# A change to a kernel

A Trainium2 kernel in Tile. Each change is traced through the code before it is run; then its result is given, and at the end why.

## The inputs

From the reference program:

~~~python
D_MODEL = 1024
BATCH = 1
SEQ = 1024
DEPTH = 1
FOX_HEADS = 8
FOX_DIM = 64
FOX_W = FOX_HEADS * FOX_DIM
DSA_HEADS = 8
DSA_DIM = 64
DSA_W = DSA_HEADS * DSA_DIM
IDX_HEADS = 8
IDX_DIM = 64
TOPK_MAX = 256
D_FF = 2816
QB = 128
ALPHA = (2.0 * DEPTH) ** 0.25
BETA = (8.0 * DEPTH) ** -0.25
LN_EPS = 1e-5
NEG_INF = -1e30
IDX_SCALE = (IDX_HEADS ** -0.5) * (IDX_DIM ** -0.5)
IN_WIDTHS = (FOX_W, FOX_W, FOX_W, FOX_HEADS,
             DSA_W, DSA_W, DSA_W, IDX_HEADS * IDX_DIM, IDX_DIM, IDX_HEADS,
             D_MODEL, D_MODEL)
IN_SCALES = (1.0, 1.0, BETA, 1.0,
             1.0, 1.0, BETA, 1.0, 1.0, 1.0,
             1.0, 1.0)
N_IN = sum(IN_WIDTHS)
kernel_name = "fox_dsa_gated_hybrid_deepnorm"
_drawn_inputs = setup_inputs
def setup_inputs(seed: int = 0) -> dict:
    key = jax.random.key(seed)
    keys = jax.random.split(key, 32)
    f32 = jnp.float32
    def nrm(k, shape, fan_in, scale=1.0):
        return jax.random.normal(k, shape, f32) * (scale * fan_in ** -0.5)
    x = jax.random.normal(keys[0], (BATCH, SEQ, D_MODEL), f32)
    in_keys = jax.random.split(keys[1], len(IN_WIDTHS))
    w_in = jnp.concatenate(
        [nrm(kk, (DEPTH, D_MODEL, w), D_MODEL, s)
         for kk, w, s in zip(in_keys, IN_WIDTHS, IN_SCALES)], axis=-1)
    b_forget = jax.random.uniform(keys[2], (DEPTH, FOX_HEADS), f32, 1.0, 6.0)
    w_branch_a = nrm(keys[3], (DEPTH, FOX_W, D_MODEL), FOX_W)
    w_branch_b = nrm(keys[4], (DEPTH, DSA_W, D_MODEL), DSA_W)
    w_out = nrm(keys[5], (DEPTH, D_MODEL, D_MODEL), D_MODEL, BETA)
    ln1_g = 1.0 + 0.02 * jax.random.normal(keys[6], (DEPTH, D_MODEL), f32)
    ln1_b = 0.02 * jax.random.normal(keys[7], (DEPTH, D_MODEL), f32)
    w_ffn_in = nrm(keys[8], (DEPTH, D_MODEL, 2 * D_FF), D_MODEL, BETA)
    w_ffn_out = nrm(keys[9], (DEPTH, D_FF, D_MODEL), D_FF, BETA)
    ln2_g = 1.0 + 0.02 * jax.random.normal(keys[10], (DEPTH, D_MODEL), f32)
    ln2_b = 0.02 * jax.random.normal(keys[11], (DEPTH, D_MODEL), f32)
    return {"x": x, "w_in": w_in, "b_forget": b_forget,
            "w_branch_a": w_branch_a, "w_branch_b": w_branch_b, "w_out": w_out,
            "ln1_g": ln1_g, "ln1_b": ln1_b,
            "w_ffn_in": w_ffn_in, "w_ffn_out": w_ffn_out,
            "ln2_g": ln2_g, "ln2_b": ln2_b}
def setup_inputs(seed=0):
    import zlib
    import numpy as np
    out = dict(_drawn_inputs(seed))
    spreads = {}
    factors = {'ln1_g': 2.732, 'ln1_b': 2.854, 'ln2_g': 2.926, 'ln2_b': 2.83}
    for name, (base, spread) in spreads.items():
        noise = np.random.default_rng([zlib.crc32(name.encode()), seed]).standard_normal(out[name].shape)
        drawn = base * np.exp(spread * noise) if base else spread * noise
        out[name] = __import__('jax').numpy.asarray(drawn.astype(out[name].dtype))
    for name, factor in factors.items():
        out[name] = (out[name] * factor).astype(out[name].dtype)
    return out
~~~

## The kernel

This version passes the check below.

~~~python
from contextlib import ExitStack
from itertools import chain
import concourse.bass as bass
import concourse.tile as tile
from concourse import mybir
from concourse._compat import with_exitstack
F32 = mybir.dt.float32
F32R = mybir.dt.float32r
BF = mybir.dt.bfloat16
I32 = mybir.dt.int32
AF = mybir.ActivationFunctionType
OP = mybir.AluOpType
AX = mybir.AxisListType
PS = bass.MemoryType.PSUM
DR = bass.MemoryType.DRAM
L = 1024
D = 1024
KT = 8
H = 8
NB = 8
FC = 22
ALPHA = 2.0 ** 0.25
LN_EPS = 1e-5
NEG = -1e30
SENT = -3e38
BIG = 2.0 ** 100
TOPK = 256
IDXT = 7
LAG = 2
W = (1, 1, 1, 1)
PW = 512
BIS = ((7, 6, 5),)
IDX_SCALE = (8 ** -0.5) * (64 ** -0.5)
NMM, NT = 2, 2
AHEAD, LASTC, HURRY = 3, 8, 100
NG = (1, 1, 2, 2, 2, 2, 2, 4)
ORDER = (3, 0, 2, 1)
PHB, PLB = 3, 3
A1 = (1, 2, 2, 2)
VD, LEAD, KSEL = 4, 5, 31
C_FQ, C_FK, C_FV, C_DQ, C_DK, C_DV, C_IQ, C_GA, C_GB, C_MISC = 0, 4, 8, 12, 16, 20, 24, 28, 36, 44
@with_exitstack
def trunk_kernel(ctx: ExitStack, tc: tile.TileContext, xT, xn, wt, wbr, wout, wfi, wfo,
                 lnp, bf, alq, alk, out):
    nc = tc.nc
    te, dve, act, pool, sp = nc.tensor, nc.vector, nc.scalar, nc.gpsimd, nc.sync
    def open_pool(name, bufs=1, **kw):
        s = ExitStack()
        p = s.enter_context(tc.tile_pool(name=name, bufs=bufs, reuse_waits="tile", **kw))
        return p, s
    cst, _c = open_pool("cst")
    ctx.enter_context(_c)
    dram, _d = open_pool("dram", space=DR)
    ctx.enter_context(_d)
    wp, _w = open_pool("wp")
    ctx.enter_context(_w)
    xm, _x = open_pool("xm")
    def f(ap):
        return ap.bitcast(F32)
    jp = wp.tile([128, 128], I32, name="jp", tag="wraw", bufs=2)
    pool.iota(jp, pattern=[[1, 128]], base=0, channel_multiplier=-1)
    identf = cst.tile([128, 128], F32, name="identf")
    dve.tensor_scalar(identf, jp, 0.0, None, op0=OP.is_equal)
    identb = cst.tile([128, 128], BF, name="identb")
    dve.tensor_copy(identb, identf)
    cmask = cst.tile([128, 128], BF, name="cmask")
    dve.tensor_scalar(cmask, jp, 0.0, NEG, op0=OP.is_gt, op1=OP.mult)
    sgn = cst.tile([128, 6, 8], F32, name="sgn")
    wab = cst.tile([128, 6, 8], F32, name="wab")
    epsb = cst.tile([128, 1], F32, name="epsb")
    dve.memset(epsb, LN_EPS)
    def load_w(src, hi=None, lo=None):
        raw = wp.tile([128, 1024], F32, name="wraw", tag="wraw", bufs=2)
        sp.dma_start(raw, src)
        if hi is None:
            hi = wp.tile([128, 1024], F32R, name="whi", tag="whi", bufs=2)
            lo = wp.tile([128, 1024], F32R, name="wlo", tag="wlo", bufs=2)
        act.activation(hi, raw, AF.Copy)
        pool.tensor_tensor(lo, raw, f(hi), op=OP.subtract)
        return hi, lo
    def mm3(ps, terms, first=True, last=True):
        n = len(terms)
        for i, (ah, al, bh, bl) in enumerate(terms):
            te.matmul(ps, ah, bh, start=(first and i == 0), stop=False)
            te.matmul(ps, al, bh, start=False, stop=False)
            te.matmul(ps, ah, bl, start=False, stop=(last and i == n - 1))
    XH, XL = [], []
    for h in range(2):
        XH.append(xm.tile([128, KT, 512], F32R, name=f"xh{h}", tag="x", bufs=4))
        XL.append(xm.tile([128, KT, 512], F32R, name=f"xl{h}", tag="x", bufs=4))
    def proj_half(ps, w, half, m=128, c0=0, n=512):
        hi, lo = w
        mm3(ps, [(hi[:, k * 128:k * 128 + m], lo[:, k * 128:k * 128 + m],
                  XH[half][:, k, c0:c0 + n], XL[half][:, k, c0:c0 + n]) for k in range(KT)])
    psA, _psA = open_pool("psA", space=PS)
    def ps_mm():
        return psA.tile([128, 512], F32, name="mm", tag="mm", bufs=NMM)
    def ps_s(nch):
        return psA.tile([128, nch, 512], F32, name="S", tag=f"S{nch}", bufs=1)
    odr = [dram.tile([4, 128, L], F32, name=f"odr{b}") for b in range(2)]
    gdr = [dram.tile([8, 128, L], F32, name=f"gdr{b}") for b in range(2)]
    fbd = dram.tile([H, 8, L], F32, name="fbd")
    ald = dram.tile([H, 2, L], F32, name="ald")
    alkd = dram.tile([2, L], F32, name="alkd")
    ydr = [dram.tile([128, D], F32, name=f"ydr{t}") for t in range(NB)]
    PAIRS = FC // 2
    abd = [[dram.tile([128, 2, 512], F32, name=f"abd{p}_{j}") for j in range(PAIRS)] for p in range(8)]
    mk, _mk = open_pool("mk")
    SM = {i: mk.tile([128, 128 * (i + 1)], F32, name=f"sm{i}") for i in range(2, 8)}
    stk, _stk = open_pool("stk")
    idx, _idx = open_pool("idx")
    def load_raw(src):
        raw = wp.tile([128, 1024], F32, name="wraw", tag="wraw", bufs=2)
        sp.dma_start(raw, src)
        return raw
    def split_w(raw, eng):
        hi = wp.tile([128, 1024], F32R, name="whi", tag="whi", bufs=2)
        lo = wp.tile([128, 1024], F32R, name="wlo", tag="wlo", bufs=2)
        act.activation(hi, raw, AF.Copy)
        eng.tensor_tensor(lo, raw, f(hi), op=OP.subtract)
        return hi, lo
    rawm = load_raw(wt[C_MISC])
    for h in range(2):
        for k in range(KT):
            xr = idx.tile([128, 512], F32, name="xr", tag=("t4", "r")[k % 2], bufs=(4, 3)[k % 2])
            sp.dma_start(xr, xT[k][:, h * 512:h * 512 + 512])
            act.activation(XH[h][:, k, :], xr, AF.Copy)
            dve.tensor_tensor(XL[h][:, k, :], xr, f(XH[h][:, k, :]), op=OP.subtract)
            if h == 0 and k == 0:
                whm, wlm = split_w(rawm, dve)
        if h == 0:
            raw0 = load_raw(wt[C_IQ])
    ik1 = idx.tile([128, L], F32R, name="ik1")
    ik2 = idx.tile([128, L], F32R, name="ik2")
    iwT = idx.tile([8, L], F32, name="iwT", tag="t4", bufs=4)
    bft = cst.tile([128, 1], F32, name="bft")
    sp.dma_start(bft[32:40], bf)
    z = idx.tile([128, L], F32, name="z", tag="t4", bufs=4)
    for h in range(2):
        s = slice(h * 512, h * 512 + 512)
        ps = ps_mm()
        proj_half(ps, (whm, wlm), h)
        act.activation(ik1[64:128, s], ps[64:128], AF.Copy)
        dve.tensor_tensor(ik2[64:128, s], ps[64:128], f(ik1[64:128, s]), op=OP.subtract)
        act.activation(iwT[0:8, s], ps[0:8], AF.Copy, scale=IDX_SCALE)
        dve.tensor_scalar(z[32:40, s], ps[32:40], bft[32:40], None, op0=OP.add)
    sp.dma_start(f(ik1[0:64]), f(ik1[64:128]))
    sp.dma_start(f(ik2[0:64]), f(ik2[64:128]))
    pw = psA.tile([128, 6, 8], F32, name="pw", tag="T", bufs=NT)
    for b in range(6):
        te.transpose(pw[:, b, :], iwT[0:8, (b + 2) * 128:(b + 3) * 128], identf[0:8, 0:8])
    act.activation(wab, pw, AF.Abs)
    act.activation(sgn, pw, AF.Sign)
    R = slice(32, 40)
    def t4(name):
        return idx.tile([128, L], F32, name=name, tag="t4", bufs=4)
    e = t4("e")
    act.activation(e[R], z[R], AF.Abs)
    act.activation(e[R], e[R], AF.Exp, scale=-1.0)
    u = t4("u")
    dve.tensor_scalar(u[R], e[R], 1.0, None, op0=OP.add)
    ln = t4("ln")
    act.activation(ln[R], u[R], AF.Ln)
    dve.scalar_tensor_tensor(e[R], u[R], 1.0, e[R], op0=OP.subtract, op1=OP.subtract)
    act.activation(u[R], ln[R], AF.Exp, scale=-1.0)
    dve.tensor_tensor(e[R], e[R], u[R], op=OP.mult)
    dve.tensor_tensor(ln[R], ln[R], e[R], op=OP.subtract)
    dve.scalar_tensor_tensor(z[R], z[R], 0.0, ln[R], op0=OP.min, op1=OP.subtract)
    one = idx.tile([128, 128], F32, name="one")
    dve.memset(one, 1.0)
    cs = e
    for b in range(NB):
        s = slice(b * 128, b * 128 + 128)
        dve.tensor_tensor_scan(cs[R, s], one[R], z[R, s], 0.0, op0=OP.mult, op1=OP.add)
    tot = cst.tile([128, NB], F32, name="tot")
    off = cst.tile([128, NB], F32, name="off")
    dve.tensor_copy(tot[R], cs[R].rearrange("p (b t) -> p b t", b=NB)[:, :, 127])
    dve.tensor_tensor_scan(off[R], one[R, :NB], tot[R], 0.0, op0=OP.mult, op1=OP.add)
    dve.tensor_tensor(off[R], off[R], tot[R], op=OP.subtract)
    dve.tensor_tensor(cs[R].rearrange("p (b t) -> p b t", b=NB),
                      cs[R].rearrange("p (b t) -> p b t", b=NB),
                      off[R][:, :, None].to_broadcast([8, NB, 128]), op=OP.add)
    rr = [idx.tile([128, L], F32R, name=f"rr{i}", tag="t4", bufs=4) for i in range(2)]
    act.activation(rr[0][R], cs[R], AF.Copy)
    dve.tensor_tensor(rr[1][R], cs[R], f(rr[0][R]), op=OP.subtract)
    sp.dma_start(fbd[:, 0, :], f(rr[0][R]))
    sp.dma_start(fbd[:, 1, :], f(rr[1][R]))
    r2 = [idx.tile([128, L], F32R, name=f"r2{i}", tag="t4", bufs=4) for i in range(2)]
    for i in range(2):
        act.activation(r2[i][R], f(rr[i][R]), AF.Copy, scale=-1.0)
        sp.dma_start(fbd[:, 6 + i, :], f(r2[i][R]))
    on = idx.tile([128, L], F32R, name="on", tag="t4", bufs=4)
    act.activation(on[R], cs[R], AF.Copy, scale=0.0, bias=1.0)
    for r in (2, 3, 4, 5):
        sp.dma_start(fbd[:, r, :], f(on[R]))
    ar = idx.tile([128, L], F32, name="ar", tag="t4", bufs=4)
    sp.dma_start(ar[0:16], alq)
    sp.dma_start(ar[32:34], alk)
    arr = idx.tile([128, L], F32R, name="arr", tag="t4", bufs=4)
    act.activation(arr[0:16], ar[0:16], AF.Copy)
    act.activation(arr[32:34], ar[32:34], AF.Copy)
    sp.dma_start(ald.rearrange("h r t -> (h r) t"), f(arr[0:16]))
    sp.dma_start(alkd, f(arr[32:34]))
    for c in range(4):
        w = split_w(raw0, pool) if c == 0 else load_w(wt[C_IQ + c])
        iq = [idx.tile([128, 768], F32R, name="iq", tag="iq", bufs=4) for _ in range(2)]
        for q, (half, c0, n, d0) in enumerate(((0, 256, 256, 0), (1, 0, 512, 256))):
            ps = ps_mm()
            proj_half(ps[:, :n], w, half, c0=c0, n=n)
            for a in range(2):
                src = ps[a * 64:a * 64 + 64, :n]
                t = iq[a][:, d0:d0 + n]
                act.activation(t[0:64], src, AF.Copy)
                dve.tensor_tensor(t[64:128], src, f(t[0:64]), op=OP.subtract)
        for a in range(2):
            h = 2 * c + a
            for i in range(2, 8):
                n = 128 * (i + 1)
                nch = 1 if n <= 512 else 2
                m = n // nch
                if nch == 1 and i == 2:
                    S = [psA.tile([128, 512], F32, name="S", tag="O", bufs=1)]
                elif i == IDXT:
                    S = [psA.tile([128, 512], F32, name="S", tag="T", bufs=NT) for _ in range(2)]
                else:
                    S = [ps_s(nch)]
                lq = iq[a][:, (i - 2) * 128:(i - 1) * 128]
                r = idx.tile([128, L], F32, name="r", tag="r", bufs=3)
                rv = r[:, :n].rearrange("p (a b) -> p a b", a=nch)
                for x in range(nch):
                    o = S[x][:, :m] if len(S) == nch == 2 else (S[0][:, x, :m] if nch == 2 or i == 3 else S[0][:, :m])
                    te.matmul(o, lq, ik1[:, x * m:x * m + m], start=True, stop=False)
                    te.matmul(o, lq, ik2[:, x * m:x * m + m], start=False, stop=True)
                    if len(S) == nch:
                        act.activation(rv[:, x], o, AF.Relu, scale=wab[:, i - 2, h:h + 1])
                if len(S) < nch:
                    act.activation(rv, S[0][:, :, :m], AF.Relu, scale=wab[:, i - 2, h:h + 1])
                if h == 0:
                    dve.tensor_scalar(SM[i], r[:, :n], sgn[:, i - 2, h:h + 1], None, op0=OP.mult)
                else:
                    dve.scalar_tensor_tensor(SM[i], r[:, :n], sgn[:, i - 2, h:h + 1], SM[i],
                                             op0=OP.mult, op1=OP.add)
    for i in range(2, 8):
        dg = SM[i][:, i * 128:]
        pool.affine_select(dg, dg, pattern=[[-1, 128]], base=0, channel_multiplier=1,
                           compare_op=OP.is_ge, fill=NEG)
    _idx.close()
    def select_by_max(i):
        for _ in range(TOPK // 8):
            m8 = mk.tile([128, 8], F32, name="m8", tag="m8", bufs=2)
            dve.max(m8, SM[i])
            dve.match_replace(SM[i], m8, SM[i], SENT)
        dve.tensor_scalar(SM[i], SM[i], SENT, -BIG, op0=OP.not_equal, op1=OP.mult)
    def select_by_bisection(blocks, tag):
        nb = len(blocks)
        def st(n, dt=I32):
            return mk.tile([128, nb], dt, name=f"{n}{tag}")
        u, mp, nt, a, u1, v1, t = (st(n) for n in ("u", "mp", "nt", "a", "u1", "v1", "t"))
        s, thr, k = (st(n, F32) for n in ("s", "thr", "k"))
        for x, i in enumerate(blocks):
            dve.memset(thr[:, x:x + 1], float(2 * TOPK - 1 - 128 * (i + 1)))
        def count(bias):
            for x, i in enumerate(blocks):
                j = at.tile([128, L], BF, name="junk", tag="junk", bufs=1)
                act.activation(j[:, :128 * (i + 1)], SM[i], AF.Sign, bias=bias(x), accum_out=s[:, x:x + 1])
            dve.tensor_tensor(a, s, thr, op=OP.is_ge)
        count(lambda x: 0.0)
        dve.tensor_scalar(u, a, 31, None, op0=OP.logical_shift_left)
        dve.tensor_scalar(mp, a, 1, None, op0=OP.subtract)
        dve.tensor_scalar(mp, mp, 0x7FFFFFFF, None, op0=OP.bitwise_and)
        for b in range(30, -1, -1):
            dve.scalar_tensor_tensor(nt, u, 1 << b, mp, op0=OP.bitwise_or, op1=OP.bitwise_xor)
            count(lambda x: f(nt)[:, x:x + 1])
            dve.scalar_tensor_tensor(u, a, b, u, op0=OP.logical_shift_left, op1=OP.bitwise_or)
        dve.tensor_scalar(u1, u, 0xFFFF, None, op0=OP.bitwise_and)
        dve.tensor_scalar(u1, u1, 1, None, op0=OP.add)
        dve.tensor_scalar(t, u, 16, None, op0=OP.logical_shift_right)
        dve.tensor_scalar(v1, u1, 16, None, op0=OP.logical_shift_right)
        dve.tensor_tensor(t, t, v1, op=OP.add)
        dve.tensor_scalar(u1, u1, 0xFFFF, None, op0=OP.bitwise_and)
        dve.scalar_tensor_tensor(u1, t, 16, u1, op0=OP.logical_shift_left, op1=OP.bitwise_or)
        dve.tensor_scalar(mp, mp, -0x80000000, None, op0=OP.bitwise_xor)
        dve.tensor_tensor(v1, u1, mp, op=OP.bitwise_xor)
        for x, i in enumerate(blocks):
            j = at.tile([128, L], BF, name="junk", tag="junk", bufs=1)
            dve.tensor_scalar(j[:, :128 * (i + 1)], SM[i], f(v1)[:, x:x + 1], 0.0, op0=OP.is_ge, op1=OP.add,
                              accum_out=s[:, x:x + 1])
        dve.tensor_scalar(a, s, float(TOPK), None, op0=OP.is_ge)
        dve.tensor_scalar(a, a, 31, 31, op0=OP.logical_shift_left, op1=OP.arith_shift_right)
        dve.tensor_tensor(v1, u, u1, op=OP.bitwise_xor)
        dve.tensor_tensor(v1, v1, a, op=OP.bitwise_and)
        dve.tensor_tensor(v1, v1, u, op=OP.bitwise_xor)
        dve.tensor_tensor(v1, v1, mp, op=OP.bitwise_xor)
        dve.tensor_scalar(t, v1, 0x7FFFFFFF, None, op0=OP.bitwise_and)
        dve.tensor_scalar(k, f(t), 2.0 ** -126, None, op0=OP.is_ge)
        dve.tensor_tensor(k, k, f(v1), op=OP.mult)
        for x, i in enumerate(blocks):
            S, ki, ci = SM[i], k[:, x:x + 1], s[:, x:x + 1]
            j = at.tile([128, L], BF, name="junk", tag="junk", bufs=1)
            dve.tensor_scalar(j[:, :128 * (i + 1)], S, ki, 0.0, op0=OP.is_gt, op1=OP.add, accum_out=ci)
            dve.tensor_scalar(ci, ci, -1.0, float(TOPK), op0=OP.mult, op1=OP.add)
            for c in range(0, 128 * (i + 1), 512):
                m = min(512, 128 * (i + 1) - c)
                Sc = S[:, c:c + m]
                e = at.tile([128, 512], BF, name="e", tag="e")[:, :m]
                cum = at.tile([128, 512], F32, name="cum", tag="cum")[:, :m]
                dve.tensor_scalar(e, Sc, ki, None, op0=OP.is_equal)
                dve.tensor_tensor_scan(cum, e, e, 0.0, op0=OP.add, op1=OP.max)
                dve.scalar_tensor_tensor(e, cum, ci, e, op0=OP.is_le, op1=OP.mult)
                if c + m < 128 * (i + 1):
                    dve.tensor_tensor(ci, ci, cum[:, m - 1:m], op=OP.subtract)
                dve.scalar_tensor_tensor(Sc, Sc, ki, e, op0=OP.is_gt, op1=OP.add)
                dve.tensor_scalar(Sc, Sc, BIG, BIG, op0=OP.mult, op1=OP.subtract)
    at, _at = open_pool("at")
    def proj_steps(ps, w, half):
        hi, lo = w
        for k in range(KT):
            mm3(ps, [(hi[:, k * 128:k * 128 + 128], lo[:, k * 128:k * 128 + 128],
                      XH[half][:, k], XL[half][:, k])], k == 0, k == KT - 1)
            yield
    def gate(br, c):
        w = load_w(wt[(C_GA, C_GB)[br] + c])
        for h in range(2):
            ps = ps_mm()
            yield from proj_steps(ps, w, h)
            g = at.tile([128, 512], F32, name="g", tag="g", bufs=2)
            act.activation(g, ps, AF.Tanh, scale=0.5)
            sp.dma_start(gdr[br][c, :, h * 512:h * 512 + 512], g)
    def project(br, pr, made):
        qc, kc, vc = ((C_FQ, C_FK, C_FV), (C_DQ, C_DK, C_DV))[br]
        T = [[stk.tile([128, L], F32R, name=nm, tag=nm, bufs=3) for nm in ("Q1", "K1", "Q2", "K2")]
             for _ in range(2)]
        w = load_w(wt[qc + pr])
        for h in range(2):
            s = slice(h * 512, h * 512 + 512)
            ps = ps_mm()
            yield from proj_steps(ps, w, h)
            for a in range(2):
                Q1 = T[a][0]
                src = ps[a * 64:a * 64 + 64]
                act.activation(Q1[0:64, s], src, AF.Copy, scale=0.125)
                dve.scalar_tensor_tensor(Q1[64:128, s], src, 0.125, f(Q1[0:64, s]),
                                         op0=OP.mult, op1=OP.subtract)
        w = load_w(wt[kc + pr])
        for h in range(2):
            s = slice(h * 512, h * 512 + 512)
            ps = ps_mm()
            yield from proj_steps(ps, w, h)
            for a in range(2):
                K1, K2 = T[a][1], T[a][3]
                src = ps[a * 64:a * 64 + 64]
                act.activation(K1[0:64, s], src, AF.Copy)
                dve.tensor_tensor(K2[0:64, s], src, f(K1[0:64, s]), op=OP.subtract)
        for a in range(2):
            hd = 2 * pr + a
            Q1, K1, Q2, K2 = T[a]
            sp.dma_start(f(Q2[0:64]), f(Q1[0:64]))
            sp.dma_start(f(K1[64:128]), f(K1[0:64]))
            if br == 0:
                sp.dma_start(f(Q2[64:68]), fbd[hd, 0:4])
                sp.dma_start(f(K2[64:68]), fbd[hd, 4:8])
            else:
                sp.dma_start(f(Q2[64:66]), ald[hd])
                sp.dma_start(f(K2[64:66]), alkd)
        V = [at.tile([128, NB, 128], F32R, name="V", tag="V", bufs=3) for _ in range(2)]
        made += [t + [v] for t, v in zip(T, V)]
        w = load_w(wt[vc + pr])
        vT = []
        def turn_v(h):
            tv = ps_mm().rearrange("p (t c) -> p t c", t=4)
            for t in range(4):
                te.transpose(tv[:, t, :], vT[h][:, t * 128:t * 128 + 128], identf)
            for a in range(2):
                src = tv[:, :, a * 64:a * 64 + 64]
                hv = V[a][:, h * 4:h * 4 + 4, 0:64]
                act.activation(hv, src, AF.Copy)
                dve.tensor_tensor(V[a][:, h * 4:h * 4 + 4, 64:128], src, f(hv), op=OP.subtract)
        for h in range(2):
            ps = ps_mm()
            for k, _ in enumerate(proj_steps(ps, w, h)):
                if h and k == VD:
                    turn_v(0)
                yield
            vT.append(at.tile([128, 512], F32, name="vT", tag="g", bufs=2))
            act.activation(vT[h], ps, AF.Copy)
        late.append(lambda: turn_v(1))
    def weigh(br, G, P, Q1, K1, Q2, K2):
        nb = 4 if br == 0 else 2
        if True:
            for i in (2 * G, 2 * G + 1):
                n = 128 * (i + 1)
                nn = max(n, 256)
                nch = 1 if n <= 512 else 2
                m = nn // nch
                S = ps_s(nch)
                qs = slice(i * 128, i * 128 + 128)
                diag = br == 0 or i < 2
                d0 = i * 128 - (nch - 1) * m
                for x in range(nch):
                    ks = slice(x * m, x * m + m)
                    te.matmul(S[:, x, :m], Q1[:, qs], K1[:, ks], start=True, stop=False)
                    if diag and x == nch - 1:
                        te.matmul(S[:, x, d0:d0 + 128], identb, cmask, start=False, stop=False)
                    te.matmul(S[:, x, :m], Q2[:64 + nb, qs], K2[:64 + nb, ks], start=False, stop=True)
                m = n // nch
                Sv = S[:, :nch, :m]
                p = at.tile([128, L], F32, name="p", tag="p", bufs=4)[:, :n]
                pv = p.rearrange("p (a b) -> p a b", a=nch)
                st = at.tile([128, 4], F32, name="st", tag="st", bufs=6)
                if diag:
                    dve.tensor_reduce(st[:, 1:2], Sv, axis=AX.XY, op=OP.max, negate=True)
                    act.activation(pv, Sv, AF.Exp, bias=st[:, 1:2], accum_out=st[:, 2:3])
                else:
                    dve.tensor_tensor_reduce(pv, Sv, SM[i].rearrange("p (a b) -> p a b", a=nch), 1.0, SENT,
                                             op0=OP.add, op1=OP.max, accum_out=st[:, 0:1])
                    dve.tensor_scalar(st[:, 1:2], st[:, 0:1], -1.0, None, op0=OP.mult)
                    act.activation(p, p, AF.Exp, bias=st[:, 1:2], accum_out=st[:, 2:3])
                dve.reciprocal(st[:, 3:4], st[:, 2:3])
                for c in range(0, n, PW):
                    pc = p[:, c:min(n, c + PW)]
                    pool.tensor_scalar(pc, pc, st[:, 3:4], 1.0, op0=OP.mult, op1=OP.mult)
                P.append(p)
                yield
    def average(br, hd, G, P, V):
        if True:
            O = psA.tile([128, 256], F32, name="O", tag="O", bufs=1)
            def turn(y):
                T = psA.tile([128, 512], F32, name="T", tag="T", bufs=NT)
                ph = at.tile([128, 512], F32R, name="ph", tag="ph", bufs=PHB)
                pl = at.tile([128, 512], F32R, name="pl", tag="pl", bufs=PLB)
                last = y == G
                blocks = [(1, 0, 0), (2, 0, 1), (3, 1, 1)] if last else \
                    [(0, 0, 0), (1, 0, 1), (2, 1, 0), (3, 1, 1)]
                if last:
                    blocks = [(2, 0, 0), (3, 0, 1), (1, 1, 1)]
                    c = 128
                    pool.memset(f(ph[:, 0:128]), 0.0)
                    pool.memset(f(pl[:, 0:128]), 0.0)
                else:
                    c = 0
                for s, jj, qq in blocks:
                    j = 2 * y + jj
                    te.transpose(T[:, s * 128:s * 128 + 128], P[qq][:, j * 128:j * 128 + 128], identf)
                act.activation(ph[:, c:], T[:, c:], AF.Copy)
                dve.tensor_tensor(pl[:, c:], T[:, c:], f(ph[:, c:]), op=OP.subtract)
                return last, ph, pl
            def gather(y, last, ph, pl):
                for jj in range(2):
                    j = 2 * y + jj
                    r0 = ((1 - jj) if last else jj) * 256
                    te.matmul(O, V[:, j, :], ph[:, r0:r0 + 256], start=(j == 0), stop=False)
                    te.matmul(O, V[:, j, :], pl[:, r0:r0 + 256], start=False, stop=(last and jj == 1))
            ready = []
            for y in range(G + 1):
                ready.append(turn(y))
                yield
                if len(ready) > LAG:
                    gather(y - LAG, *ready.pop(0))
                    if y < G or ready:
                        yield
            while ready:
                gather(G + 1 - len(ready), *ready.pop(0))
                if ready:
                    yield
            o = at.tile([64, 256], F32, name="o", tag="o", bufs=3)
            act.activation(o, O[64:128], AF.Copy)
            dve.tensor_tensor(o, O[0:64], o, op=OP.add)
            r0 = (hd % 2) * 64
            sp.dma_start(odr[br][hd // 2, r0:r0 + 64, G * 256:G * 256 + 256], o)
            yield
    gates = [gate(br, c) for br in range(2) for c in range(8)]
    units = [[] for _ in range(8)]
    late = []
    def filler():
        count = 0
        for n in range(8):
            for g in [gates.pop(0) for _ in range(NG[n])] + \
                    ([project(*divmod(n + 1, 4), units[n + 1])] if n < 7 else []):
                for _ in g:
                    count += 1
                    if late and count >= VD:
                        late.pop()()
                    yield
                count = 0
        while late:
            late.pop()()
    total = [16 * g + (48 if n < 7 else 0) for n, g in enumerate(NG)]
    done = [0]
    def fill(work, upto):
        while done[0] < upto:
            done[0] += 1
            next(work, None)
    def scores(k, P):
        n, a, G = todo[k]
        return weigh(n // 4, G, P, *units[n][a][:4])
    todo = [(n, a, G) for n in range(8) for a in range(2) for G in ORDER]
    order = tc.manual_schedule(engines={te.engine})
    order.__enter__()
    for _ in project(0, 0, units[0]):
        pass
    work = filler()
    P = []
    for _ in scores(0, P):
        fill(work, done[0] + LEAD)
    lead = done[0]
    for k, (n, a, G) in enumerate(todo):
        Pn = []
        ahead = scores(k + 1, Pn) if k < 63 else iter(())
        back = average(n // 4, 2 * (n % 4) + a, G, P, units[n][a][4])
        nb = 2 * (G + 1)
        slots = [back] * nb
        slots.insert(A1[G], ahead)
        slots.insert(0, ahead)
        if k == KSEL:
            for blocks in BIS:
                select_by_bisection(blocks, blocks[0])
            for i in range(2, 8):
                if not any(i in blocks for blocks in BIS):
                    select_by_max(i)
        at0 = done[0]
        part = sum(W[g] for _, _, g in todo[8 * n:k + 1])
        goal = sum(total[:n]) + total[n] * part // (2 * sum(W)) + lead * (64 - k) // 64
        for x, g in enumerate(slots):
            next(g, None)
            fill(work, at0 + (goal - at0) * (x + 1) // len(slots))
        for g in (ahead, back):
            for _ in g:
                pass
        P = Pn
    for _ in work:
        pass
    order.__exit__(None, None, None)
    _at.close()
    _psA.close()
    psB, _psB = open_pool("psB", space=PS)
    def ps_b():
        return psB.tile([128, 512], F32, name="ob", tag="ob", bufs=4)
    _stk.close()
    _mk.close()
    bp, _bp = open_pool("bp")
    wo, _wo = open_pool("wo", side="right")
    WOH, WOL = [], []
    for k in range(KT):
        WOH.append(wo.tile([128, D], F32R, name=f"woh{k}"))
        WOL.append(wo.tile([128, D], F32R, name=f"wol{k}"))
    def load_raw_b(src, shape):
        raw = bp.tile(shape, F32, name="braw", tag="braw", bufs=2)
        sp.dma_start(raw, src)
        return raw
    def load_o(o, br, s):
        for k in range(0, 4, 2):
            raw = load_raw_b(odr[br][k:k + 2, :, s].rearrange("k p t -> p k t"), [128, 2, 512])
            act.activation(o[:, 0, k:k + 2], raw, AF.Copy)
            dve.tensor_tensor(o[:, 1, k:k + 2], raw, f(o[:, 0, k:k + 2]), op=OP.subtract)
    def load_wb(br, c2):
        raw = load_raw(wbr[br, c2])
        wh, wl = (wp.tile([128, 1024], F32R, name=n, tag=n, bufs=2) for n in ("whi", "wlo"))
        act.activation(wh, raw, AF.Copy)
        pool.tensor_tensor(wl[:, 0:512], raw[:, 0:512], f(wh[:, 0:512]), op=OP.subtract)
        dve.tensor_tensor(wl[:, 512:1024], raw[:, 512:1024], f(wh[:, 512:1024]), op=OP.subtract)
        return wh, wl
    MH, ML, WB = [None] * 2, [None] * 2, [None] * 2
    for h in (1, 0):
        s = slice(h * 512, h * 512 + 512)
        if h:
            O = [xm.tile([128, 2, 4, 512], F32R, name=f"oh{br}", tag="x", bufs=4) for br in range(2)]
        else:
            O = [bp.tile([128, 2, 4, 512], F32R, name=f"ol{br}") for br in range(2)]
        MH[h] = xm.tile([128, KT, 512], F32R, name=f"mh{h}", tag="x", bufs=4)
        ML[h] = xm.tile([128, KT, 512], F32R, name=f"ml{h}", tag="x", bufs=4)
        load_o(O[0], 0, s)
        load_o(O[1], 1, s)
        for c2 in (range(4) if h else range(3, -1, -1)):
            m = []
            for br in range(2):
                if h or c2 < 3:
                    with tc.high_priority(offset=HURRY):
                        WB[br] = load_wb(br, c2)
                wh, wl = WB[br]
                for x in range(2):
                    c = 2 * c2 + x
                    g = bp.tile([128, 512], F32, name="g", tag="g", bufs=7)
                    sp.dma_start(g, gdr[br][c, :, s])
                    ps = ps_b()
                    mm3(ps, [(wh[:, b0:b0 + 128], wl[:, b0:b0 + 128], O[br][:, 0, k], O[br][:, 1, k])
                             for k, b0 in enumerate(range(x * 512, x * 512 + 512, 128))])
                    dve.scalar_tensor_tensor(g, g, 1.0, ps, op0=OP.add, op1=OP.mult)
                    m.append(g)
                    if br:
                        dve.tensor_tensor(g, g, m[x], op=OP.add)
                        act.activation(MH[h][:, c], g, AF.Copy, scale=0.5)
                        dve.scalar_tensor_tensor(ML[h][:, c], g, 0.5, f(MH[h][:, c]),
                                                 op0=OP.mult, op1=OP.subtract)
            k = c2 + 4 * (1 - h)
            raw = load_raw_b(wout[k * 128:k * 128 + 128], [128, 1024])
            act.activation(WOH[k], raw, AF.Copy)
            pool.tensor_tensor(WOL[k], raw, f(WOH[k]), op=OP.subtract)
    _bp.close()
    order = tc.manual_schedule(engines={te.engine})
    order.__enter__()
    fin, _fin = open_pool("fin")
    TOK = [(t + 4) % NB for t in range(NB)]
    Y = [fin.tile([128, D], F32, name=f"y{t}") for t in range(NB)]
    for t in range(NB):
        sp.dma_start(Y[t], xn[TOK[t] * 128:TOK[t] * 128 + 128])
    def ln_vec(pool_, i):
        v = pool_.tile([128, D], F32, name=f"ln{i}")
        sp.dma_start(v, lnp[i:i + 1].to_broadcast([128, D]))
        return v
    def add_half(y, ns, ps, bs, n):
        dve.scalar_tensor_tensor(y[:, ns], y[:, ns], ALPHA, ps, op0=OP.mult, op1=OP.add)
        dve.bn_stats(bs[:, n, :], y[:, ns])
    def layer_norm(pool_, y, bs, g, b, spread=False):
        mv = pool_.tile([128, 6], F32, name="mv", tag="mv", bufs=2)
        dve.bn_aggr(mv[:, 0:2], bs)
        act.activation(mv[:, 2:3], mv[:, 1:2], AF.Sqrt, bias=epsb)
        dve.reciprocal(mv[:, 3:4], mv[:, 2:3])
        dve.tensor_scalar(mv[:, 4:5], mv[:, 1:2], LN_EPS, mv[:, 3:4], op0=OP.add, op1=OP.mult)
        dve.scalar_tensor_tensor(mv[:, 5:6], mv[:, 4:5], -0.5, mv[:, 3:4], op0=OP.mult, op1=OP.mult)
        dve.scalar_tensor_tensor(mv[:, 4:5], mv[:, 5:6], 1.5, mv[:, 3:4], op0=OP.add, op1=OP.mult)
        for n in range(2):
            ns = slice(n * 512, n * 512 + 512)
            dve.scalar_tensor_tensor(y[:, ns], y[:, ns], mv[:, 0:1], g[:, ns], op0=OP.subtract, op1=OP.mult)
            if spread:
                act.activation(y[:, ns], y[:, ns], AF.Copy, scale=mv[:, 4:5])
                pool.tensor_tensor(y[:, ns], y[:, ns], b[:, ns], op=OP.add)
            else:
                dve.scalar_tensor_tensor(y[:, ns], y[:, ns], mv[:, 4:5], b[:, ns], op0=OP.mult, op1=OP.add)
            yield ns
    def turn(src, h, l):
        tp = psB.tile([128, 4, 128], F32, name="tp", tag="tp", bufs=4)
        for k in range(4):
            te.transpose(tp[:, k, :], src[:, k * 128:k * 128 + 128], identf)
        act.activation(h, tp, AF.Copy)
        dve.tensor_tensor(l, tp, f(h), op=OP.subtract)
    x0h = xm.tile([128, KT, 512], F32R, name="x0h", tag="x", bufs=4)
    x0l = xm.tile([128, KT, 512], F32R, name="x0l", tag="x", bufs=4)
    x1h = xm.tile([128, KT, 512], F32R, name="x1h", tag="x", bufs=4)
    x1l = xm.tile([128, KT, 512], F32R, name="x1l", tag="x", bufs=4)
    B11, B21 = ((x0h[:, q * 4:q * 4 + 4], x0l[:, q * 4:q * 4 + 4]) for q in range(2))
    B22, T1 = ((x1h[:, q * 4:q * 4 + 4], x1l[:, q * 4:q * 4 + 4]) for q in range(2))
    def first_half(t):
        s = slice(t * 128, t * 128 + 128)
        for q, (h, l) in enumerate((B11, B21)):
            turn(Y[t][:, q * 512:q * 512 + 512], h[:, :, s], l[:, :, s])
    def sums(t, eng):
        a, b = slice(0, 512), slice(512, 1024)
        y, z = Y[t], Y[t + 4]
        r = fin.tile([128, 512], F32, name="r2", tag="r2", bufs=4)
        eng.tensor_tensor(y[:, a], z[:, a], y[:, a], op=OP.subtract)
        eng.tensor_tensor(r, z[:, b], y[:, a], op=OP.subtract)
        eng.tensor_tensor(z[:, a], z[:, b], z[:, a], op=OP.subtract)
        eng.tensor_tensor(y[:, b], y[:, b], r, op=OP.subtract)
        return [(r, T2), (z[:, a], T3), (y[:, a], T1), (z[:, b], B22), (y[:, b], T4)]
    g1, b1 = ln_vec(fin, 0), ln_vec(fin, 1)
    T2, T3, T4 = [], [], []
    made = []
    for t in range(NB):
        half, c0 = divmod(TOK[t] * 128, 512)
        bs = fin.tile([128, 2, 6], F32, name="bs", tag="bs", bufs=2)
        for n in range(2):
            ns = slice(n * 512, n * 512 + 512)
            ps = ps_b()
            mm3(ps, [(MH[half][:, k, c0:c0 + 128], ML[half][:, k, c0:c0 + 128],
                      WOH[k][:, ns], WOL[k][:, ns]) for k in range(KT)])
            add_half(Y[t], ns, ps, bs, n)
        for _ in layer_norm(fin, Y[t], bs, g1, b1):
            pass
        sp.dma_start(ydr[t], Y[t])
        if t >= 4:
            first_half(t - 4)
            made.append(sums(t - 4, pool if t < 7 else dve))
    _wo.close()
    ffr, _ffr = open_pool("ffr", side="right")
    for T, n in ((T2, "t2"), (T3, "t3"), (T4, "t4")):
        T += [ffr.tile([128, 4, 512], F32R, name=f"{n}{x}") for x in "hl"]
    turns = [(src, [v[:, :, t * 128:t * 128 + 128] for v in T]) for t, m in enumerate(made) for src, T in m]
    def some_turns(n):
        for src, (h, l) in turns[:n]:
            turn(src, h, l)
        del turns[:n]
    ring = [(wp, "whi", 2), (wp, "wlo", 2), (wp, "whi", 2), (wp, "wlo", 2)] + [(ffr, "ws", 2)] * 2
    def slot():
        at_ = ring.pop(0)
        ring.append(at_)
        return at_[0].tile([128, 2, 512], F32R, name="w", tag=at_[1], bufs=at_[2])
    def split(s, raw):
        act.activation(s[:, 0], raw, AF.Copy)
        pool.tensor_tensor(s[:, 1], raw, f(s[:, 0]), op=OP.subtract)
    def product(ps, w, x, first=True, last=True):
        mm3(ps, [(w[:, 0, k * 128:k * 128 + 128], w[:, 1, k * 128:k * 128 + 128], x[0][:, k], x[1][:, k])
                 for k in range(4)], first, last)
    def c11(bank, w, between=None):
        ps = bank()
        product(ps, w[0], B11)
        u = ffr.tile([128, 2, 512], F32, name="u", tag="u", bufs=AHEAD)
        act.activation(u[:, 0], ps, AF.Copy)
        if between:
            between()
        ps = bank()
        product(ps, w[1], B21)
        dve.tensor_tensor(u[:, 1], ps, u[:, 0], op=OP.add)
        act.activation(u[:, 1], u[:, 1], AF.Silu)
        return u
    ahead = []
    some_turns(4)
    for c in range(AHEAD):
        raw = load_raw(wfi[c])
        w = [slot(), slot()]
        split(w[0], raw[:, 0:512])
        split(w[1], raw[:, 512:1024])
        ahead.append(c11(ps_b, w, lambda: some_turns(4)))
        some_turns(4)
    _fin.close()
    _psB.close()
    psC, _psC = open_pool("psC", space=PS)
    def ps_c():
        return psC.tile([128, 512], F32, name="pb", tag="pb", bufs=8)
    ffl, _ffl = open_pool("ffl")
    ring[0:0] = [(ffl, "wt0", 1)]
    ring += [(ffl, f"wt{k}", 1) for k in range(1, 4)]
    for c in range(FC):
        g = load_raw(wfi[c])
        up = ffl.tile([128, 1024], F32, name="wup", tag="wup", bufs=2)
        sp.dma_start(up, wfi[FC + c])
        g1_, g2_, u1_, u2_ = g[:, 0:512], g[:, 512:1024], up[:, 0:512], up[:, 512:1024]
        new = c >= len(ahead)
        a11, a12 = (slot(), slot()) if new else (None, None)
        s2, s3, s1, s4, a22 = (slot() for _ in range(5))
        r1, r2, r3, r4 = (ffl.tile([128, 512], F32, name="ss", tag="ss", bufs=4) for _ in range(4))
        dve.tensor_tensor(r1, u1_, u2_, op=OP.add)
        dve.tensor_tensor(r2, r1, g1_, op=OP.subtract)
        dve.tensor_tensor(r3, g1_, u1_, op=OP.subtract)
        dve.tensor_tensor(r4, g2_, r2, op=OP.subtract)
        if new:
            split(a11, g1_)
            split(a12, g2_)
        split(s2, r2)
        split(s3, r3)
        split(s1, r1)
        split(s4, r4)
        split(a22, u2_)
        u = c11(ps_c, (a11, a12)) if new else ahead[c]
        h = ffl.tile([128, 2, 512], F32, name="h", tag="h", bufs=3)
        U, sg, h0, h1 = u[:, 0], u[:, 1], h[:, 0], h[:, 1]
        def add(to, w, x, *more):
            ps = ps_c()
            product(ps, w, x)
            for o, i in ((to, to), *more) if to is not None else more:
                dve.tensor_tensor(o, ps, i, op=OP.add)
        add(U, s2, T2)
        add(None, s3, T3, (h0, U))
        add(None, s1, T1, (h1, h0), (U, U))
        add(U, s4, B22)
        act.activation(U, U, AF.Silu)
        add(h0, a22, T4)
        dve.tensor_tensor(h1, h1, U, op=OP.mult)
        dve.tensor_tensor(h0, h0, sg, op=OP.mult)
        j, x = divmod(c, 2)
        cols = slice(x * 256, x * 256 + 256)
        wb = ffl.tile([128, 4, 256], F32, name="wb", tag="wb", bufs=1)
        for y in range(2):
            rows = wfo[(2 * j + y) * 128:(2 * j + y + 1) * 128]
            sp.dma_start(wb[:, 2 * y:2 * y + 2], rows.rearrange("p (a n) -> p a n", a=2)[:, :, cols])
        b11, b12, b21, b22 = (wb[:, y] for y in range(4))
        dve.tensor_tensor(b11, b12, b11, op=OP.subtract)
        dve.tensor_tensor(b12, b22, b12, op=OP.subtract)
        dve.tensor_tensor(b22, b22, b11, op=OP.subtract)
        dve.tensor_tensor(b21, b21, b22, op=OP.subtract)
        for p, b in ((5, b11), (7, b12), (6, b22), (4, b21)):
            sp.dma_start(abd[p][j][:, 1, cols], b)
        if x == 0:
            even, even_u = h, U
            continue
        a11, a21, a12, a22 = even[:, 0], even[:, 1], h0, h1
        for p, a in ((1, a11), (2, a12), (4, a22)):
            sp.dma_start(abd[p][j][:, 0], a)
        q2, q3, q4 = U, sg, even_u
        dve.tensor_tensor(q3, a11, a21, op=OP.subtract)
        dve.tensor_tensor(a21, a21, a22, op=OP.add)
        dve.tensor_tensor(q2, a21, a11, op=OP.subtract)
        dve.tensor_tensor(q4, a12, q2, op=OP.subtract)
        for p, a in ((7, q3), (5, a21), (6, q2), (3, q4)):
            sp.dma_start(abd[p][j][:, 0], a)
    _ffl.close()
    _ffr.close()
    _psC.close()
    fe, _fe = open_pool("fe")
    fy, _fy = open_pool("fy", side="right")
    psD, _psD = open_pool("psD", space=PS)
    fring = []
    def prepare(p, j):
        k = len(fring)
        fring.append(None)
        if k % 2 == 0:
            big = xm.tile([128, 2, 4, 512], F32R, name="fs", tag="x", bufs=4) if k // 2 % 6 < 4 else \
                fe.tile([128, 2, 4, 512], F32R, name="fs", tag="fs", bufs=2)
            fring[k] = big
        s = fring[k - k % 2][:, k % 2]
        if 2 <= k < 6:
            raw = f(wp.tile([128, 1024], F32R, name="w", tag=("whi", "wlo")[k % 2], bufs=2))
        elif k < 7 or k % 3 == 0:
            raw = wp.tile([128, 1024], F32, name="wraw", tag="wraw", bufs=2)
        else:
            raw = fe.tile([128, 1024], F32, name="fraw", tag="fraw", bufs=4)
        if p > 3:
            sp.dma_start(raw, abd[p][j].rearrange("p a n -> p (a n)"))
        else:
            r0, c0 = (2 * j + (p > 1)) * 128, (p > 2) * 512
            sp.dma_start(raw[:, 512:1024], wfo[r0:r0 + 128, c0:c0 + 512])
            sp.dma_start(raw[:, 0:512], abd[p][j][:, 0])
        act.activation(s[:, 0:2].rearrange("p a n -> p (a n)"), raw, AF.Copy)
        dve.tensor_tensor(s[:, 2], raw[:, 0:512], f(s[:, 0]), op=OP.subtract)
        pool.tensor_tensor(s[:, 3], raw[:, 512:1024], f(s[:, 1]), op=OP.subtract)
        return s[:, 0], s[:, 2], s[:, 1], s[:, 3]
    def step(acc, t, tiles, j):
        s = slice(t * 128, t * 128 + 128)
        mm3(acc[t], [(ah[:, s], al[:, s], bh, bl) for ah, al, bh, bl in tiles], j == 0, j + len(tiles) == PAIRS)
    us = [fy.tile([128, 512], F32, name=f"us{t}") for t in range(4)]
    bss = [fy.tile([128, 2, 6], F32, name=f"bs{t}") for t in range(NB)]
    yt, V2 = [], []
    ha, hb = slice(0, 512), slice(512, 1024)
    def scaled(o, i):
        dve.scalar_tensor_tensor(o, o, ALPHA, i, op0=OP.mult, op1=OP.add)
    def plus(o, ps, a=None):
        dve.tensor_tensor(o, ps, o if a is None else a, op=OP.add)
    def closing(p, t, ps):
        y, z = (yt + [None] * NB)[t:t + 5:4]
        u, bs, bz = us[t], bss[t], bss[t + 4]
        if p == 1:
            act.activation(u, ps, AF.Copy)
        elif p == 2:
            scaled(y[:, ha], ps)
            plus(y[:, ha], u)
            dve.bn_stats(bs[:, 0, :], y[:, ha])
        elif p == 6:
            plus(u, ps)
            scaled(z[:, ha], u)
        elif p == 5:
            v = fy.tile([128, 512], F32, name="v", tag="v", bufs=2)
            plus(v, ps, u)
            scaled(y[:, hb], v)
            scaled(z[:, hb], v)
        elif p == 3:
            plus(y[:, hb], ps)
            dve.bn_stats(bs[:, 1, :], y[:, hb])
            for ns in layer_norm(fy, y, bs, *V2, True):
                sp.dma_start(out[TOK[t] * 128:TOK[t] * 128 + 128, ns], y[:, ns])
        elif p == 7:
            plus(z[:, hb], ps)
            dve.bn_stats(bz[:, 1, :], z[:, hb])
            plus(z[:, ha], ps)
        else:
            plus(z[:, ha], ps)
            dve.bn_stats(bz[:, 0, :], z[:, ha])
            for ns in layer_norm(fy, z, bz, *V2, t < 2):
                sp.dma_start(out[t * 128:t * 128 + 128, ns], z[:, ns])
    for p in (1, 2, 6, 5, 3, 7, 4):
        acc = [psD.tile([128, 512], F32, name="acc", tag="acc", bufs=8) for _ in range(4)]
        tiles = []
        for j in range(PAIRS):
            if j == 8 and p in (2, 6):
                for t in range(4):
                    yt.append(fy.tile([128, D], F32, name=f"y{len(yt)}"))
                    sp.dma_start(yt[-1], ydr[len(yt) - 1])
            elif j == 4 and p == 5:
                V2.extend((ln_vec(fy, 2), ln_vec(fy, 3)))
            if p == 1 and j < 6:
                with tc.high_priority(offset=HURRY):
                    tiles.append(prepare(p, j))
            else:
                tiles.append(prepare(p, j))
            if p != 4 or j < PAIRS - LASTC:
                for t in range(4):
                    step(acc, t, tiles[j:], j)
        for t in range(4):
            if p == 4:
                step(acc, t, tiles[PAIRS - LASTC:], PAIRS - LASTC)
            closing(p, t, acc[t])
    order.__exit__(None, None, None)
    _psD.close()
    _fe.close()
    _x.close()
    _fy.close()
def _layout(i):
    import numpy as np
    def chunks(w):
        k, n = w.shape
        return w.reshape(k // 128, 128, n // 128, 128).transpose(2, 1, 0, 3)
    x = np.asarray(i["x"])[0]
    w = np.asarray(i["w_in"])[0]
    misc = np.zeros((1024, 128), w.dtype)
    misc[:, 0:8] = w[:, 3656:3664]
    misc[:, 32:40] = w[:, 1536:1544]
    misc[:, 64:128] = w[:, 3592:3656]
    tr = np.concatenate([w[:, 0:1536], w[:, 1544:3080], w[:, 3080:3592], w[:, 3664:5712], misc], axis=1)
    wt = chunks(tr).reshape(-1, 128, 1024)
    wbr = np.stack([chunks(np.asarray(i[n])[0]) for n in ("w_branch_a", "w_branch_b")])
    wbr = wbr.reshape(2, 4, 2, 128, 512).transpose(0, 1, 3, 2, 4).reshape(2, 4, 128, 1024)
    wfi = chunks(np.asarray(i["w_ffn_in"])[0]).reshape(-1, 128, 1024)
    lnp = np.stack([np.asarray(i[n])[0] for n in ("ln1_g", "ln1_b", "ln2_g", "ln2_b")])
    t = np.arange(1024, dtype=np.float32)
    alq = np.zeros((16, 1024), np.float32)
    for h in range(8):
        alq[2 * h] = -(2.0 ** -(h + 1)) * t
        alq[2 * h + 1] = 2.0 ** -(h + 1)
    alk = np.stack([np.ones(1024, np.float32), t])
    return {"xT": x.T, "xn": x, "wt": wt, "wbr": wbr, "wout": np.asarray(i["w_out"])[0],
            "wfi": wfi, "wfo": np.asarray(i["w_ffn_out"])[0], "lnp": lnp,
            "bf": np.asarray(i["b_forget"]).reshape(8, 1), "alq": alq, "alk": alk}
def kernel(**inputs):
    import numpy as _np
    import concourse.bacc as _bacc
    import concourse.tile as _tile
    from concourse import mybir as _mybir
    from concourse.bass_utils import run_bass_kernel_spmd as _run
    nc = _bacc.Bacc("TRN2", target_bir_lowering=False, num_devices=1)
    arrays, args = {}, {}
    for name, a in _layout(inputs).items():
        a = _np.ascontiguousarray(a)
        arrays[f"in_{name}_dram"] = a
        args[name] = nc.dram_tensor(f"in_{name}_dram", a.shape, _mybir.dt.from_np(a.dtype),
                                    kind="ExternalInput").ap()
    args["xT"] = args["xT"].rearrange("(k p) t -> k p t", p=128)
    o = nc.dram_tensor("out_0_dram", (1024, 1024), _mybir.dt.float32, kind="ExternalOutput").ap()
    with _tile.TileContext(nc) as tc:
        trunk_kernel(tc, **args, out=o)
    r = _run(nc, [arrays], core_ids=[0])
    return r.results[0]["out_0_dram"].reshape(1, 1024, 1024)
~~~

## The check

Each version is built for the chip and then run in the instruction-level simulator with its race detector on. The run must end, and the outputs must be finite and agree with the reference within bounds. A version can fail by a data race, a semaphore race, a deadlock, NaN or inf, wrong values, a read of memory that it has not written, or a refusal by the build. The simulator fills memory that was never written with NaN and refuses most reads of bytes that still belong to an earlier tile. Tile gives a tile its slot at its first write; tiles of one tag take their slots in the order in which the code first writes them, while other ready work may be reordered; a deadlock over slots is found when the kernel is built.

## Change 1, to the kernel above

~~~diff
--- before.py
+++ after.py
@@ -33,7 +33,7 @@
 IDX_SCALE = (8 ** -0.5) * (64 ** -0.5)
 NMM, NT = 2, 2
 AHEAD, LASTC, HURRY = 3, 8, 100
-NG = (1, 1, 2, 2, 2, 2, 2, 4)
+NG = (0, 1, 2, 2, 2, 2, 2, 4)
 ORDER = (3, 0, 2, 1)
 PHB, PLB = 3, 3
 A1 = (1, 2, 2, 2)
@@ -201,6 +201,18 @@
     act.activation(arr[32:34], ar[32:34], AF.Copy)
     sp.dma_start(ald.rearrange("h r t -> (h r) t"), f(arr[0:16]))
     sp.dma_start(alkd, f(arr[32:34]))
+    def proj_steps(ps, w, half):
+        hi, lo = w
+        for k in range(KT):
+            mm3(ps, [(hi[:, k * 128:k * 128 + 128], lo[:, k * 128:k * 128 + 128],
+                  XH[half][:, k], XL[half][:, k])], k == 0, k == KT - 1)
+            yield
+    def half_gate(br, c, w, h, tile):
+        ps = ps_mm()
+        yield from proj_steps(ps, w, h)
+        g = tile()
+        act.activation(g, ps, AF.Tanh, scale=0.5)
+        sp.dma_start(gdr[br][c, :, h * 512:h * 512 + 512], g)
     for c in range(4):
         w = split_w(raw0, pool) if c == 0 else load_w(wt[C_IQ + c])
         iq = [idx.tile([128, 768], F32R, name="iq", tag="iq", bufs=4) for _ in range(2)]
@@ -212,6 +224,10 @@
                 t = iq[a][:, d0:d0 + n]
                 act.activation(t[0:64], src, AF.Copy)
                 dve.tensor_tensor(t[64:128], src, f(t[0:64]), op=OP.subtract)
+        if c == 0:
+            wg = load_w(wt[C_GA])
+        first = half_gate(0, 0, wg, c, lambda: idx.tile([128, L], F32, name="r", tag="r", bufs=3)[:, :512]) \
+            if c < 2 else iter(())
         for a in range(2):
             h = 2 * c + a
             for i in range(2, 8):
@@ -240,6 +256,10 @@
                 else:
                     dve.scalar_tensor_tensor(SM[i], r[:, :n], sgn[:, i - 2, h:h + 1], SM[i],
                                              op0=OP.mult, op1=OP.add)
+                if a or i > 4:
+                    next(first, None)
+        for _ in first:
+            pass
     for i in range(2, 8):
         dg = SM[i][:, i * 128:]
         pool.affine_select(dg, dg, pattern=[[-1, 128]], base=0, channel_multiplier=1,
@@ -312,20 +332,10 @@
                 dve.scalar_tensor_tensor(Sc, Sc, ki, e, op0=OP.is_gt, op1=OP.add)
                 dve.tensor_scalar(Sc, Sc, BIG, BIG, op0=OP.mult, op1=OP.subtract)
     at, _at = open_pool("at")
-    def proj_steps(ps, w, half):
-        hi, lo = w
-        for k in range(KT):
-            mm3(ps, [(hi[:, k * 128:k * 128 + 128], lo[:, k * 128:k * 128 + 128],
-                      XH[half][:, k], XL[half][:, k])], k == 0, k == KT - 1)
-            yield
     def gate(br, c):
         w = load_w(wt[(C_GA, C_GB)[br] + c])
         for h in range(2):
-            ps = ps_mm()
-            yield from proj_steps(ps, w, h)
-            g = at.tile([128, 512], F32, name="g", tag="g", bufs=2)
-            act.activation(g, ps, AF.Tanh, scale=0.5)
-            sp.dma_start(gdr[br][c, :, h * 512:h * 512 + 512], g)
+            yield from half_gate(br, c, w, h, lambda: at.tile([128, 512], F32, name="g", tag="g", bufs=2))
     def project(br, pr, made):
         qc, kc, vc = ((C_FQ, C_FK, C_FV), (C_DQ, C_DK, C_DV))[br]
         T = [[stk.tile([128, L], F32R, name=nm, tag=nm, bufs=3) for nm in ("Q1", "K1", "Q2", "K2")]
@@ -468,7 +478,7 @@
             r0 = (hd % 2) * 64
             sp.dma_start(odr[br][hd // 2, r0:r0 + 64, G * 256:G * 256 + 256], o)
             yield
-    gates = [gate(br, c) for br in range(2) for c in range(8)]
+    gates = [gate(br, c) for br in range(2) for c in range(8)][1:]
     units = [[] for _ in range(8)]
     late = []
     def filler():
~~~

### Trace

1. The hunks in order:
- `NG[0]` goes from 1 to 0. It feeds `filler`, `total` and every `goal`.
- `proj_steps` moves above the indexer loop. The new `half_gate` uses PSUM tag `mm` and DRAM `gdr`, and takes its output tile from a callable.
- At `c == 0`, `wg = load_w(wt[C_GA])` adds one tile each on `wraw`, `whi` and `wlo`. `first` is a generator for `c < 2`, with its output on idx tag `r`.
- `next(first, None)` follows each indexer block when `a or i > 4`, and then `first` is drained.
- `gate` now delegates to `half_gate`.
- `gates` loses its first element.

2. Does the early gate compute the right thing? `half_gate(0, 0, wg, c, ...)` runs with h=0 at c=0 and h=1 at c=1, writing `gdr[0][0, :, 0:512]` and then `512:1024`. `wt[C_GA]` is what `gate(0, 0)` loaded. `XH` and `XL` are written for both halves before the misc projection. The parameter `tile` shadows the module only inside `half_gate`, where the module is not needed. The lambda reads neither `c` nor `h`. The values are right.

3. Do the weight slots hold? The `whi` order is misc, IQ0, wg, IQ1, IQ2, IQ3 over two slots. wg takes misc's slot after the `ik` projections. IQ1 takes IQ0's slot after the c=0 projections. IQ2 takes IQ1's or wg's slot, and their last readers, the c=1 projections and the c=1 gate, are traced before IQ2 is loaded. `wraw` runs jp, rawm, raw0, the wg raw, IQ1, and each predecessor's readers come earlier. No cycle here.

4. How do the generator trips fall? For a=0, i=5,6,7 give 3 calls, and a=1 gives 6, so 9. `proj_steps` yields 8 times, and the ninth call emits the Tanh and the DMA. This comes after the `r` use of i=7, so the gate's `r` tile is the next of tag `r` and takes one of its three slots, and its DMA reader frees it. The draining loop has nothing left to run.

5. Can the open accumulation collide with the score matmuls? Those use tags `O`, `S1`, `S2` and `T`, and the gate uses `mm`. The banks are mm 2, S1 1, S2 2, O 1, T 2, which is 8. `start` is true only at k=0 and i=0. The Trainium skill (PSUM) says a first matmul clears the bits of its own bank in the quadrants written; this bank holds one group. Closed. Tanh reads PSUM and writes SBUF fp32, which is legal on ScalarE.

6. Do the gate counts agree? `NG` now sums to 0+1+2*5+4 = 15 and `gates` has 15 entries. Chunk (0,0) was written in step 2, so all of `gdr` is written.

7. What does `filler` do first now? For n=0 there are no gates, so its first generator is `project(0, 1, units[1])`. The Q projection of half 0 is in fill steps 1-8. Step 9 emits that half's copies and starts Q half 1 (9-16). Step 17 emits those copies and the first K half 0 matmul. Before the change, 16 gate steps came first, so this K matmul sat in step 33.

8. Which `Q1` slots exist? `stk.tile(... tag=nm, bufs=3)` gives three. `units[0]` fills two and `units[1][0]` the third. `units[1][1]` gets its slot at `act.activation(Q1[0:64, s], src, AF.Copy, scale=0.125)` for a=1, so it needs the `Q1` of `units[0][0]` released. The readers of that tile include the `Q1` matmuls of every score block of k=0..3, since `todo` begins with n=0, a=0 and G=3,0,2,1.

9. When are those scores traced? The lead-in traces k=0 and fills 5 after each of two yields, so `done` = 10 and `lead` = 10. `total[0]` = 48. The goals are:
- k=0: 48*1//8 + 10*64//64 = 16.
- k=1: 12 + 630//64 = 21.
- k=2: 18 + 620//64 = 27.

`scores(3)` is `ahead` in iteration k=2. Its first block is at x=0 with `done` = 21. Slots for G=2 are ahead, back, back, ahead and four backs, so its second block is at x=3, after 21 + 6*3//8 = 23 fills. Both come after step 17, which is traced during k=1.

10. Can step 17's matmul run without the fourth `Q1` slot? It needs an `mm` bank, and `NMM` = 2. The tiles are A (Q half 0, step 1), B (the late `turn_v(1)` of project(0,0), popped at count 4), C (Q half 1, step 9) and D (K half 0, step 17). B is freed by its V copies, so at best C takes B's bank. A is read by `src = ps[a * 64:a * 64 + 64]` for a=1, which writes the `Q1` of `units[1][1]`. C's a=1 copies write the same tile. Neither A nor C is released until that slot exists. D has no bank.

11. Can TensorE pass D and do `scores(3)` first? The section is inside `tc.manual_schedule(engines={te.engine})`, which keeps TensorE in the order of the code. The Trainium skill (TensorE) also says matmuls stay in program order and only weight loads are pulled ahead. So D waits for A or C, these wait for the fourth `Q1`, that waits for the release of the first, that waits for the `scores(3)` matmuls, and they stand behind D. This is a closed cycle.

12. Does the same arithmetic clear the old version? With `total[0]` = 64 the goals were 18, 25, 33. The second block of `scores(3)` came after 25 + 8*3//8 = 28 fills, and K half 0 began at step 33. The order was open by about five steps, so the count agrees with a passing kernel.

13. Are later units affected? For n=1 a 16-step gate still precedes `project`. The base is 48; k=9 gives 48+16+8 = 72, 24 steps into the unit, and k=10 gives 80. `scores(11)` is finished near step 27 of the unit, and its K projection starts at step 33. That one is open. Only unit 0 closes the cycle.

14. Weighing: the early gate is sound in values, banks and weight slots. Removing the 16 gate steps moves the K projection of the second pair ahead of the last scores that release a `Q1` slot. With three `Q1` slots, two `mm` banks and a fixed TensorE order, the cycle does not depend on timing. The forecast is a deadlock over slots, found when the kernel is built.

Verdict before the run: it deadlocks (chance of passing: 7 in 100).

### Result

The version deadlocked.

~~~text
DeadlockException: Deadlock detected!
Tile Q1_1352 (needed by I-1411, InstActivation from kernel.py::351) is waiting for a slot of tag 'Q1' (without tag= or offset=, a tile's tag is its name) of pool 'stk' (bufs=3); all of that tag's slots are held by Q1_1120, Q1_1124, Q1_1348.
Tile mm_1539 (needed by I-1540, InstMatmult from kernel.py::84) is waiting for a slot of tag 'mm' (without tag= or offset=, a tile's tag is its name) of pool 'psA' (bufs=2); all of that tag's slots are held by mm_1362, mm_1413.
Tile whi_2009 (needed by I-2011, InstActivation from kernel.py::78) is waiting for a slot of tag 'whi' (without tag= or offset=, a tile's tag is its name) of pool 'wp' (bufs=2); all of that tag's slots are held by whi_1535, whi_1764.
Tile Q2_1354 (needed by I-1758, InstDMACopy from kernel.py::370) is waiting for a slot of tag 'Q2' (without tag= or offset=, a tile's tag is its name) of pool 'stk' (bufs=3); all of that tag's slots are held by Q2_1122, Q2_1126, Q2_1350.
Tile wraw_2421 (needed by I-2422, InstDMACopy from kernel.py::74) is waiting for a slot of tag 'wraw' (without tag= or offset=, a tile's tag is its name) of pool 'wp' (bufs=2); all of that tag's slots are held by wraw_2007, wraw_2247.
If the tiles on a line above must be live at the same time, raise bufs= for their tag or give some of them another tag.
  line 936, in kernel: with _tile.TileContext(nc) as tc:
~~~

## Trying a fix

Steps 7 to 11 found this cycle: Q1_1352 is the fourth `Q1`, and mm_1539 is step 10's D, kept out by A and C, mm_1362 and mm_1413. The `NG` line sets it off. Unit 0 needs its 16 leading gate steps; `NG[7]` must give up the gate instead.

~~~diff
--- before.py
+++ after.py
@@ -34,5 +34,5 @@
 NMM, NT = 2, 2
 AHEAD, LASTC, HURRY = 3, 8, 100
-NG = (0, 1, 2, 2, 2, 2, 2, 4)
+NG = (1, 1, 2, 2, 2, 2, 2, 3)
 ORDER = (3, 0, 2, 1)
 PHB, PLB = 3, 3
~~~

The sum stays 15 and `total[0]` returns to 64, so K half 0 is again at step 33, behind `scores(3)`. Units 0 to 6 keep the passing counts. In unit 7, `total` is 48: k=56 fills from 529 to 535, and `turn_v(1)`, at step 532, comes at x=4, before the gather at x=8 that reads its half of `V`. The remaining risk is a fault in the early gate, hidden by this deadlock; the trace found none. Chance of passing: 88 in 100.

The patched version passed the check.

The run confirms that one leading gate in unit 0 lifts the deadlock and that no second fault was hidden. The patched version was not run on a chip. The patch cures the fault for the check. It keeps the early gate but gives up the shorter unit 0; unit 7 has the one gate fewer. "`NG[7]` must give up the gate instead" is too strong: the counts need a sum of 15, and any unit with more than one gate could give one up as far as the cycle of steps 7 to 11 goes; unit 1 could not, since without its gate its K projection would stand ahead of `scores(11)` in the same way. "Unit 0 needs its 16 leading gate steps" holds for three `Q1` slots, two `mm` banks, this order of the scores and these goals for the fills.

## Why change 1 failed

The rule comes from the code (`bufs=3`, `NMM` = 2, fixed TensorE order) and the message: a matmul that opens a new `mm` tile may not stand before the last matmuls that release the operand slot for which the copies out of the held `mm` tiles wait. Before the change, the 16 gate steps at the head of unit 0 kept K half 0 behind `scores(3)`.

On a chip. The build stops while the instructions are being ordered, so no program exists and nothing reaches a chip.

The trace in hindsight. Steps 7 to 11 decided it and hold. Step 12's goals and its margin from 28 to 33 hold for unit 0 of the patched version too. Step 13's 72 and 80 recount correctly for the failing version; with `total[0]` back at 64, the base of unit 1 and both goals rise by 16. The patched version keeps the early gate, so the pass bears out steps 2 to 5 for the simulator.

To carry over. When filler work that stands ahead of a projection is removed or moved away under a fixed TensorE order, recount at which fill step the projection needs its next PSUM tile, and compare that with the last matmuls that must release the operand slot its pending copies wait for.
